# A change to a kernel

A Trainium2 kernel in Tile for eight cores. Each change is traced through the code before it is run; then its result is given, and at the end why.

## The inputs

From the reference program:

~~~python
D_MODEL = 2048
BATCH = 1
SEQ = 256
DEPTH = 1
F32 = jnp.float32
CHUNK = 64
N_META = 16
N_MIXERS = 3
CONV_WIDTH = 31
MLA_HEADS = D_MODEL // 128
MLA_Q_LORA = D_MODEL // 4
MLA_KV_LORA = D_MODEL // 8
MLA_NOPE = 128
MLA_ROPE = 64
MLA_V = 128
ROPE_THETA = 10000.0
Q_BLOCK = 128
HGRN_HEAD_DIM = 128
HGRN_HEADS = D_MODEL // HGRN_HEAD_DIM
HGRN_BLOCK = 16
N_EXPERTS = 32
N_GROUPS = 4
EXPERTS_PER_GROUP = N_EXPERTS // N_GROUPS
TOP_K = 2
EXPERT_FF = D_MODEL // 4
MOE_BLOCK = 256
DEEPNORM_ALPHA = (2 * DEPTH) ** 0.25
DEEPNORM_BETA = (8 * DEPTH) ** -0.25
N_CONV_LAYERS = len(range(0, DEPTH, N_MIXERS))
N_MLA_LAYERS = len(range(1, DEPTH, N_MIXERS))
N_HGRN_LAYERS = len(range(2, DEPTH, N_MIXERS))
LN_EPS = 1e-5
RMS_EPS = 1e-6
kernel_name = 'hybrid_chunk_causal_conv_mla_hgrn2_moe'
~~~

The reference program's inputs, by name, type and shape, before any split over the cores:

~~~text
x: bfloat16 [1, 256, 2048]
meta_tokens: bfloat16 [16, 2048]
ln_mix_g: bfloat16 [1, 2048]
ln_mix_b: bfloat16 [1, 2048]
ln_ffn_g: bfloat16 [1, 2048]
ln_ffn_b: bfloat16 [1, 2048]
conv_pw1_w: bfloat16 [1, 2048, 4096]
conv_pw1_b: bfloat16 [1, 4096]
conv_dw_w: bfloat16 [1, 31, 2048]
conv_dw_b: bfloat16 [1, 2048]
conv_ln_g: bfloat16 [1, 2048]
conv_ln_b: bfloat16 [1, 2048]
conv_pw2_w: bfloat16 [1, 2048, 2048]
conv_pw2_b: bfloat16 [1, 2048]
mla_wdq: bfloat16 [0, 2048, 512]
mla_q_norm_g: bfloat16 [0, 512]
mla_wuq: bfloat16 [0, 512, 3072]
mla_wdkv: bfloat16 [0, 2048, 320]
mla_kv_norm_g: bfloat16 [0, 256]
mla_wukv: bfloat16 [0, 256, 4096]
mla_wo: bfloat16 [0, 2048, 2048]
hgrn_w_in: bfloat16 [0, 2048, 8192]
hgrn_lb_logits: bfloat16 [1, 2048]
hgrn_norm_g: bfloat16 [0, 128]
hgrn_wo: bfloat16 [0, 2048, 2048]
router_w: bfloat16 [2048, 32]
router_b: bfloat16 [32]
moe_w_gate: bfloat16 [1, 32, 2048, 512]
moe_w_up: bfloat16 [1, 32, 2048, 512]
moe_w_down: bfloat16 [1, 32, 512, 2048]
~~~

## The kernel

This version passes the check below. Lines that stand in the diff are not repeated here, as marked.

~~~python
import contextlib
from concourse import bass, mybir
BF = mybir.dt.bfloat16
F32 = mybir.dt.float32
AF = mybir.ActivationFunctionType
ALU = mybir.AluOpType
AX = mybir.AxisListType
CORES = ("core_a", "core_b", "hbm")
D = 2048
T = 256
L = 272
NM = 16
KT = 16
W = 31
FF = 512
C = 64
ALPHA = 2.0 ** 0.25
# ... lines 18 to 29 stand in the diff
        self.at += -(-n // 32) * 32
        return t
def input_shard_spec():
    return {
        "conv_dw_w": (None, None, CORES),
        "conv_dw_b": (None, CORES),
        "conv_ln_g": (None, CORES),
        "conv_ln_b": (None, CORES),
        "conv_pw2_w": (None, None, CORES),
        "conv_pw2_b": (None, CORES),
        "moe_w_gate": (None, CORES, None, None),
        "moe_w_up": (None, CORES, None, None),
        "moe_w_down": (None, CORES, None, None),
    }
def kernel(tc, ins, outs):
    nc = tc.nc
    V, S, G, PE, SP = nc.vector, nc.scalar, nc.gpsimd, nc.tensor, nc.sync
    out = outs[0]
    with (
        tc.sbuf_pool(name="keep", bufs=1) as keep,
        tc.sbuf_pool(name="wa", bufs=NA) as wa,
        tc.sbuf_pool(name="moe", bufs=2) as moe,
        tc.psum_pool(name="ps", bufs=8) as psum,
        contextlib.ExitStack() as outer,
# ... lines 54 to 62 stand in the diff
        identb = keep.tile([128, 128], BF, name="identb")
# ... lines 64 to 74 stand in the diff
        bsel = keep.tile([4, 128], BF, name="bsel")
        vec4 = keep.tile([4, 4, 512], BF, name="vec4")
        lnv = keep.tile([128, 4, 512], BF, name="lnv")
        gcon = keep.tile([128, 32], F32, name="gcon")
        bcon = keep.tile([128, 32], F32, name="bcon")
# ... lines 80 to 86 stand in the diff
        xt = keep.tile([128, KT, 4 * C], BF, name="xt")
        G.memset(identf[:], 0.0)
        G.affine_select(out=identf[:], in_=identf[:], compare_op=ALU.not_equal, fill=1.0, base=0,
# ... lines 90 to 101 stand in the diff
                cc.wait_inc(cc.sems[i], inc, acquire=[acq if acq is not None else dst])
            chunk_no = [0]
            def chunk(src):
                i = chunk_no[0] % (NA + NB)
                chunk_no[0] += 1
                wt = (wa if i < NA else wb).tile([128, 512], BF, tag="w", name=f"w{chunk_no[0]}")
                SP.dma_start(out=wt[:], in_=src)
                return wt
            if True:
                cl = outer.enter_context(tc.sbuf_pool(name="cl", bufs=1))
                conv, late = Bump(cl), Bump(cl)
                early_cm = tc.sbuf_pool(name="early", bufs=1)
                early = early_cm.__enter__()
                xin = early.tile([128, 2, D], BF, name="xin")
                meta = early.tile([NM, D], BF, name="meta")
                w1 = early.tile([128, KT, 2, 256], BF, name="w1")
                w2 = conv.tile([128, KT, 256], BF, name="w2")
                sm = early.tile([104, 128], BF, name="sm")
                rw = conv.tile([128, KT, 32], BF, name="rw")
                gb2 = conv.tile([128, 2, KT], BF, name="gb2")
# ... lines 122 to 131 stand in the diff
                            out=w1[:, kk * 4:(kk + 1) * 4, ag, :],
# ... lines 133 to 151 stand in the diff
                        in_=ins["x"][0, :, bass.ds(pid * 256, 256)].rearrange("(s t p) f -> t s p f", t=2, p=16)[t])
                SP.dma_start(out=b2[:], in_=ins["conv_pw2_b"][0, :].partition_broadcast(128))
                SP.dma_start(out=rw[:], in_=ins["router_w"][:, :].rearrange("(p k) e -> p k e", k=KT))
                SP.dma_start(out=rwo[:], in_=ins["router_w"][bass.ds(pid * 256, 256), :].rearrange("(c p) e -> p c e", p=128))
                SP.dma_start(out=gb2[:, 0], in_=ins["ln_mix_g"][0, :].rearrange("(p k) -> p k", k=KT))
                SP.dma_start(out=gb2[:, 1], in_=ins["ln_mix_b"][0, :].rearrange("(p k) -> p k", k=KT))
                SP.dma_start(out=rbias[:], in_=ins["router_b"][:].partition_broadcast(128))
                for i, n in enumerate(["ln_mix_g", "ln_mix_b", "ln_ffn_g", "ln_ffn_b"]):
                    SP.dma_start(out=vec4[:, i, :], in_=ins[n][0, :].rearrange("(b f) -> b f", f=512))
                G.memset(upper[:], 0.0)
# ... lines 162 to 174 stand in the diff
                    tp = ps(f"tp{g0}", (128, 3, L), BF)
# ... lines 176 to 203 stand in the diff
                    V.scalar_tensor_tensor(out=u[:, c, 14:14 + L], in0=p1[0][c][:], scalar=cst[:, 62 + c:63 + c],
# ... lines 205 to 236 stand in the diff
                    for t in range(2):
                        PE.matmul(pbb[:, q, t * 128:(t + 1) * 128], lhsT=cs[:, q, t:t + 1].to_broadcast([128, 128]),
                                  rhs=identf[:], start=(q == 0 and t == 0), stop=True, skip_group_check=True)
# ... lines 240 to 245 stand in the diff
                for c in range(2):
                    gsc, bsc = cst[:, 68 + c:69 + c], cst[:, 70 + c:71 + c]
                    S.activation(sg2[:, c], dlt[:, c], AF.Sigmoid, bias=bsc, scale=gsc)
                    V.tensor_scalar(out=dlt[:, c], in0=dlt[:, c], scalar1=gsc, scalar2=bsc, op0=ALU.mult, op1=ALU.add)
                    V.tensor_tensor(out=act[:, c].rearrange("q (t s p) -> q s t p", t=2, p=16),
# ... lines 251 to 256 stand in the diff
                gmix = cst[:, 72:88]
                gown = conv.tile([128, 2], F32, name="gown")
                V.tensor_copy(gown[:], cst[:, bass.ds(pidv * 2 + 72, 2)])
                for c in range(2):
                    V.tensor_scalar(out=grw[:, c], in0=rwo[:, c], scalar1=gown[:, c:c + 1], scalar2=None, op0=ALU.mult)
                pg = ps("pgcon", (128, 2, 32))
                for i in range(2):
                    for k in range(KT):
                        PE.matmul(pg[:, i], lhsT=gb2[:, i, k:k + 1].to_broadcast([128, 128]), rhs=rw[:, k, :],
# ... lines 266 to 271 stand in the diff
                V.tensor_reduce(out=red16[:], in_=identf[:].rearrange("m (r p) -> m p r", p=16), axis=AX.X, op=ALU.add)
                for t in range(2):
                    V.tensor_copy(red[:, t, t * 16:(t + 1) * 16], red16[:])
                    V.tensor_copy(own[:, t, t * 16:(t + 1) * 16], identb[:, bass.ds(pidv * 16, 16)])
                q32 = conv.tile([128, 32], F32, name="q32")
                V.tensor_reduce(out=q32[:], in_=identf[:].rearrange("m (b j) -> m j b", j=32), axis=AX.X, op=ALU.add)
                V.tensor_copy(quad[:].rearrange("m (b j) -> m b j", j=32), q32[:].unsqueeze(1).to_broadcast([128, 4, 32]))
                for i in range(4):
                    pl = ps(f"plnv{i}")
                    PE.matmul(pl[:], lhsT=bsel[:], rhs=vec4[:, i, :], start=True, stop=True)
# ... lines 282 to 288 stand in the diff
                        lh = every1[:, k // 2, k % 2, t * 128:(t + 1) * 128]
                        PE.matmul(pm[:], lhsT=lh, rhs=w2[:, k, :], start=(k == 0), stop=(k == KT - 1))
# ... lines 291 to 297 stand in the diff
                    hT = conv.tile([128, 2, 128], F32, name=f"hT{t}")
                    S.copy(hT[:], ph[:])
                    pl = ps(f"plog{t}", (128, 32))
# ... lines 301 to 362 stand in the diff
                ml = late.tile([128, 2, 4], BF, name="ml")
                gl = late.tile([128, 2, 4], F32, name="gl")
                V.tensor_copy(ml[:], oh1[:].rearrange("p t g e -> p t (g e)")[:, :, bass.ds(pidv * 4, 4)])
                V.tensor_tensor(out=gl[:], in0=sc[:].rearrange("p t g e -> p t (g e)")[:, :, bass.ds(pidv * 4, 4)],
                                in1=gmx[:].unsqueeze(2).to_broadcast([128, 2, 4]), op=ALU.mult)
                pp = ps("ppos", (128, 2, 4))
                PE.matmul(pp[:], lhsT=upper[:], rhs=ml[:], start=True, stop=False, skip_group_check=True)
                PE.matmul(pp[:, 1], lhsT=onesb[:], rhs=ml[:, 0], start=False, stop=True, skip_group_check=True)
                pos = late.tile([128, 2, 4], F32, name="pos")
                V.tensor_scalar(out=pos[:], in0=ml[:], scalar1=-1000.0, scalar2=1000.0, op0=ALU.mult, op1=ALU.add)
                V.tensor_tensor(out=pos[:], in0=pos[:], in1=pp[:], op=ALU.add)
                selm = late.tile([128, 2, 4, C], BF, name="selm")
                sgm = late.tile([128, 2, 4, C], BF, name="sgm")
# ... lines 376 to 382 stand in the diff
                    if k % 2 == 0:
                        V.tensor_scalar(out=xt[:, k], in0=px[:], scalar1=cst[:, 72 + k:73 + k], scalar2=cst[:, 88 + k:89 + k],
# ... lines 385 to 401 stand in the diff
                                PE.matmul(pe[:, gu, j], lhsT=wt[:, j * 128:(j + 1) * 128], rhs=xt[:, k, e * C:(e + 1) * C],
                                          start=(k == 0 and gu == 0 and j == 0), stop=(k == KT - 1), skip_group_check=True)
                    sgx = moe.tile([128, 4, C], F32, name="sgx")
                    ht = late.tile([128, 4, C], BF, name=f"ht{e}")
                    S.activation(sgx[:], pe[:, 0], AF.Sigmoid)
                    V.tensor_tensor(out=sgx[:], in0=sgx[:], in1=pe[:, 0], op=ALU.mult)
                    V.tensor_tensor(out=ht[:], in0=sgx[:], in1=pe[:, 1], op=ALU.mult)
                    hts.append(ht)
                pz = ps("pz")
                for b in range(4):
                    for t in range(2):
                        PE.matmul(pz[b * 32:(b + 1) * 32, :], lhsT=own[:, t, :], rhs=z[:, t, b * 512:(b + 1) * 512],
                                  start=(t == 0), stop=(t == 1), tile_position=(0, 32 * b))
                V.tensor_tensor(out=base[:], in0=pz[:], in1=lnv[:, 0], op=ALU.mult)
                V.tensor_tensor(out=base[:], in0=base[:], in1=lnv[:, 1], op=ALU.add)
                V.tensor_scalar(out=base[:], in0=base[:], scalar1=ALPHA, scalar2=None, op0=ALU.mult)
                fin = ps("fin")
                for b in range(4):
                    ys = []
                    for pr in range(2):
                        py = ps(f"py{b}{pr}")
                        for k in range(4):
                            for h in range(2):
                                e = 2 * pr + h
                                wt = chunk(ins["moe_w_down"][0, e, k * 128:(k + 1) * 128, b * 512:(b + 1) * 512])
                                PE.matmul(py[h * C:(h + 1) * C, :], lhsT=hts[e][:, k, :], rhs=wt[:], start=(k == 0),
                                          stop=(k == 3), tile_position=(0, h * C), skip_group_check=True)
                        y = moe.tile([128, 512], BF, name=f"y{pr}")
                        if pr == 0:
                            S.copy(y[:], py[:])
                        else:
                            V.tensor_copy(y[:], py[:])
                        ys.append(y)
                    yp = late.tile([128, 2, 512], BF, name=f"yp{b}")
                    for t in range(2):
                        pq = ps(f"pq{b}{t}")
                        for pr in range(2):
                            PE.matmul(pq[:], lhsT=sgt[:, pr, t, :], rhs=ys[pr][:], start=(pr == 0), stop=(pr == 1))
                        if t == 0:
# ... lines 441 to 447 stand in the diff
                f = late.tile([128, 512], F32, name="f")
                fsq = late.tile([128, 512], F32, name="fsq")
                fst = late.tile([128, 2], F32, name="fst")
                V.scalar_tensor_tensor(out=f[:], in0=fin[:], scalar=1.0, in1=base[:], op0=ALU.mult, op1=ALU.add,
                                       accum_out=fst[:, 0:1])
                S.activation(fsq[:], f[:], AF.Square, accum_out=fst[:, 1:2])
                pf = ps("pf", (128, 2))
                PE.matmul(pf[:], lhsT=quad[:], rhs=fst[:], start=True, stop=True)
                fm = late.tile([128, 2], F32, name="fm")
                fr = late.tile([128, 1], F32, name="fr")
                V.tensor_scalar(out=fm[:], in0=pf[:], scalar1=1.0 / D, scalar2=None, op0=ALU.mult)
                V.tensor_tensor(out=fr[:], in0=fm[:, 0:1], in1=fm[:, 0:1], op=ALU.mult)
                V.tensor_tensor(out=fr[:], in0=fm[:, 1:2], in1=fr[:], op=ALU.subtract)
                V.tensor_scalar(out=fr[:], in0=fr[:], scalar1=LN_EPS, scalar2=None, op0=ALU.add)
                G.tensor_tensor(out=fr[:], in0=fr[:], in1=mhalf[:, 0:1], op=ALU.pow)
# ... lines 463 to 469 stand in the diff
                        out=out[0].rearrange("(s j) (b f) -> b j s f", j=32, f=512)[b],
                        in_=every3[b * 32:(b + 1) * 32, :, :],
                    )
~~~

## The check

Each version is built for the chip and then run in the instruction-level simulator with its race detector on. The run must end, and the outputs must be finite and agree with the reference within bounds. A version can fail by a data race, a semaphore race, a deadlock, NaN or inf, wrong values, a read of memory that it has not written, or a refusal by the build. The simulator fills memory that was never written with NaN and refuses most reads of bytes that still belong to an earlier tile. Tile gives a tile its slot at its first write; tiles of one tag take their slots in the order in which the code first writes them, while other ready work may be reordered; a deadlock over slots is found when the kernel is built.

## Change 1, to the kernel above

~~~diff
--- before.py
+++ after.py
@@ -18,12 +18,11 @@
 LN_EPS = 1e-5
 NA = 44
 NB = 52
-MSG = 162
 class Bump:
     def __init__(self, pool):
         self.pool, self.at = pool, 0
     def tile(self, shape, dtype, name):
-        n = 4 if dtype == F32 else 2
+        n = 2 if dtype == BF else 4
         for x in shape[1:]:
             n *= x
         t = self.pool.tile(shape, dtype, name=name, offset=self.at)
@@ -54,9 +53,10 @@
     ):
         def ps(name, shape=(128, 512), dt=F32):
             return psum.tile(list(shape), dt, tag="ps", name=name)
-        every0 = keep.tile([8, 512], F32, name="every0")
+        every0 = keep.tile([128, 8, 4], F32, name="every0")
         every1 = keep.tile([128, 8, 2, T], BF, name="every1")
-        every2 = keep.tile([128, 8, 2, MSG], F32, name="every2")
+        everyh = [keep.tile([128, 8, T], BF, name=f"everyh{t}") for t in range(2)]
+        every2 = keep.tile([128, 8, 2, 34], F32, name="every2")
         rc = [keep.tile([128, 2, 512], BF, name=f"rc{b}") for b in range(4)]
         every3 = keep.tile([128, 8, 512], BF, name="every3")
         cst = keep.tile([128, 104], F32, name="cst")
@@ -64,11 +64,9 @@
         identf = keep.tile([128, 128], F32, name="identf")
         onesb = keep.tile([128, 128], BF, name="onesb")
         mhalf = keep.tile([128, 2], F32, name="mhalf")
-        onesf = keep.tile([8, 128], F32, name="onesf")
         upper = keep.tile([128, 128], BF, name="upper")
         iota_s = keep.tile([128, C], F32, name="iota_s")
-        key8 = keep.tile([128, 8], F32, name="key8")
-        key4 = keep.tile([128, 4], F32, name="key4")
+        iota8 = keep.tile([128, 8], F32, name="iota8")
         red = keep.tile([128, 2, 32], BF, name="red")
         own = keep.tile([128, 2, 32], BF, name="own")
         quad = keep.tile([128, 128], F32, name="quad")
@@ -80,7 +78,8 @@
         rbias = keep.tile([128, 32], BF, name="rbias")
         grw = keep.tile([128, 2, 32], F32, name="grw")
         hres = keep.tile([128, 2, T], F32, name="hres")
-        msg = keep.tile([128, 2, MSG], F32, name="msg")
+        msh = keep.tile([128, 2, T], BF, name="msh")
+        msf = keep.tile([128, 2, 34], F32, name="msf")
         base = keep.tile([128, 512], F32, name="base")
         z = keep.tile([128, 2, D], BF, name="z")
         sgt = keep.tile([128, 2, 2, 128], BF, name="sgt")
@@ -90,12 +89,13 @@
                         pattern=[[-1, 128]], channel_multiplier=1)
         V.tensor_copy(identb[:], identf[:])
         V.memset(onesb[:], 1.0)
-        V.memset(onesf[:], 1.0)
+        wide = keep.tile([128, 512], BF, name="wide")
+        V.memset(wide[:], 0.0)
         G.memset(mhalf[:], -0.5)
         with tc.collective(
             replica_groups=[list(range(8))],
-            shared_outs=[every0[:], every1[:], every2[:], *[r[:] for r in rc], every3[:]],
-            sems=8,
+            shared_outs=[every0[:], every1[:], everyh[0][:], everyh[1][:], every2[:], *[r[:] for r in rc], every3[:]],
+            sems=10,
         ) as cc:
             def send(i, dst, src, acq=None, **kw):
                 inc = cc.remote_dma_broadcast_einops(dst, src, remote_sem=cc.sems[i], **kw)
@@ -122,10 +122,20 @@
                 rwo = conv.tile([128, 2, 32], BF, name="rwo")
                 xres = conv.tile([128, 2, T], BF, name="xres")
                 b2 = conv.tile([128, T], BF, name="b2")
-                SP.dma_start(out=xin[:, 0], in_=ins["x"][0, 0:128, :])
-                SP.dma_start(out=xin[:, 1], in_=ins["x"][0, 128:256, :])
-                SP.dma_start(out=meta[:], in_=ins["meta_tokens"][:, :])
                 pid = SP.partition_id()
+                S.dma_start(out=xin[:, 0], in_=ins["x"][0, 0:128, :])
+                S.dma_start(out=xin[:, 1], in_=ins["x"][0, 128:256, :])
+                S.dma_start(out=meta[:], in_=ins["meta_tokens"][:, :])
+                for c in range(2):
+                    S.dma_start(out=sm[c * 31:(c + 1) * 31, :], in_=ins["conv_dw_w"][0, :, c * 128:(c + 1) * 128])
+                for ag in range(2):
+                    SP.dma_start(out=sm[62 + 2 * ag:64 + 2 * ag, :],
+                                 in_=ins["conv_pw1_b"][0, bass.ds(pid * 256 + ag * D, 256)].rearrange("(c p) -> c p", p=128))
+                S.dma_start(out=sm[66:68, :], in_=ins["conv_dw_b"][0, :].rearrange("(c p) -> c p", p=128))
+                S.dma_start(out=sm[68:70, :], in_=ins["conv_ln_g"][0, :].rearrange("(c p) -> c p", p=128))
+                S.dma_start(out=sm[70:72, :], in_=ins["conv_ln_b"][0, :].rearrange("(c p) -> c p", p=128))
+                S.dma_start(out=sm[72:88, :], in_=ins["ln_mix_g"][0, :].rearrange("(c p) -> c p", p=128))
+                S.dma_start(out=sm[88:104, :], in_=ins["ln_mix_b"][0, :].rearrange("(c p) -> c p", p=128))
                 for kk in range(4):
                     for ag in range(2):
                         SP.dma_start(
@@ -133,19 +143,9 @@
                             in_=ins["conv_pw1_w"][0, kk * 512:(kk + 1) * 512, bass.ds(pid * 256 + ag * D, 256)].rearrange(
                                 "(k p) f -> p k f", p=128),
                         )
-                pida = S.partition_id()
-                for c in range(2):
-                    S.dma_start(out=sm[c * 31:(c + 1) * 31, :], in_=ins["conv_dw_w"][0, :, c * 128:(c + 1) * 128])
-                for ag in range(2):
-                    S.dma_start(out=sm[62 + 2 * ag:64 + 2 * ag, :],
-                                in_=ins["conv_pw1_b"][0, bass.ds(pida * 256 + ag * D, 256)].rearrange("(c p) -> c p", p=128))
-                S.dma_start(out=sm[66:68, :], in_=ins["conv_dw_b"][0, :].rearrange("(c p) -> c p", p=128))
-                S.dma_start(out=sm[68:70, :], in_=ins["conv_ln_g"][0, :].rearrange("(c p) -> c p", p=128))
-                S.dma_start(out=sm[70:72, :], in_=ins["conv_ln_b"][0, :].rearrange("(c p) -> c p", p=128))
-                S.dma_start(out=sm[72:88, :], in_=ins["ln_mix_g"][0, :].rearrange("(c p) -> c p", p=128))
-                S.dma_start(out=sm[88:104, :], in_=ins["ln_mix_b"][0, :].rearrange("(c p) -> c p", p=128))
-                SP.dma_start(out=w2[:, 0:8], in_=ins["conv_pw2_w"][0, 0:1024, :].rearrange("(k p) f -> p k f", p=128))
-                SP.dma_start(out=w2[:, 8:16], in_=ins["conv_pw2_w"][0, 1024:2048, :].rearrange("(k p) f -> p k f", p=128))
+                for kk in range(4):
+                    SP.dma_start(out=w2[:, kk * 4:(kk + 1) * 4],
+                                 in_=ins["conv_pw2_w"][0, kk * 512:(kk + 1) * 512, :].rearrange("(k p) f -> p k f", p=128))
                 for t in range(2):
                     SP.dma_start(
                         out=xres[:, t],
@@ -162,13 +162,17 @@
                 G.affine_select(out=upper[:], in_=upper[:], compare_op=ALU.is_gt, fill=1.0, base=1,
                                 pattern=[[-1, 128]], channel_multiplier=1)
                 G.iota(iota_s[:], pattern=[[1, C]], base=0, channel_multiplier=0, allow_small_or_imprecise_dtypes=True)
-                G.iota(key8[:], pattern=[[-1, 8]], base=8, channel_multiplier=0, allow_small_or_imprecise_dtypes=True)
-                G.iota(key4[:], pattern=[[-1, 4]], base=4, channel_multiplier=0, allow_small_or_imprecise_dtypes=True)
+                G.iota(iota8[:], pattern=[[1, 8]], base=0, channel_multiplier=0, allow_small_or_imprecise_dtypes=True)
                 G.memset(bsel[:], 1.0)
                 G.affine_select(out=bsel[:], in_=bsel[:], compare_op=ALU.is_ge, fill=0.0, base=0,
                                 pattern=[[1, 128]], channel_multiplier=-32)
                 G.affine_select(out=bsel[:], in_=bsel[:], compare_op=ALU.is_ge, fill=0.0, base=31,
                                 pattern=[[-1, 128]], channel_multiplier=32)
+                pwarm = ps("pwarm")
+                sgd = early.tile([128, 1], F32, name="sgd")
+                S.activation(sgd[:], mhalf[:, 0:1], AF.Sigmoid)
+                for i in range(6):
+                    PE.matmul(pwarm[:], lhsT=onesb[:], rhs=wide[:], start=True, stop=True)
                 xT = early.tile([128, KT, L], BF, name="xT")
                 for g0 in range(0, KT, 3):
                     n = min(3, KT - g0)
@@ -176,28 +180,36 @@
                     for i in range(n):
                         k = g0 + i
                         cs = slice(k * 128, (k + 1) * 128)
-                        PE.transpose(tp[:, i, 0:16], meta[:, cs], identb[0:16, 0:16])
                         PE.transpose(tp[:, i, 16:144], xin[:, 0, cs], identb[:])
                         PE.transpose(tp[:, i, 144:272], xin[:, 1, cs], identb[:])
+                        PE.transpose(tp[:, i, 0:16], meta[:, cs], identb[0:16, 0:16])
                     if (g0 // 3) % 2 == 0:
                         V.tensor_copy(xT[:, g0:g0 + n, :], tp[:, 0:n, :])
                     else:
                         S.copy(xT[:, g0:g0 + n, :], tp[:, 0:n, :])
-                tps = ps("tps", (128, 104), BF)
-                PE.transpose(tps[:], sm[:], identb[0:104, 0:104])
-                V.tensor_copy(cst[:], tps[:])
+                    if g0 == 3:
+                        tps = ps("tps", (128, 104), BF)
+                        PE.transpose(tps[:], sm[:], identb[0:104, 0:104])
+                        V.tensor_copy(cst[:], tps[:])
                 dg = early.tile([128, 2 * W, 128], BF, name="dg")
                 for j in range(2 * W):
-                    eng = G if j % 3 == 2 else V
-                    eng.tensor_scalar(out=dg[:, j, :], in0=identb[:], scalar1=cst[:, j:j + 1], scalar2=None, op0=ALU.mult)
+                    dj, sj = dg[:, j, :], cst[:, j:j + 1]
+                    if j % 8 in (2, 6):
+                        G.tensor_scalar(out=dj, in0=identb[:], scalar1=sj, scalar2=None, op0=ALU.mult)
+                    elif j % 8 in (0, 4):
+                        S.activation(dj, identb[:], AF.Copy, scale=sj)
+                    else:
+                        V.tensor_scalar(out=dj, in0=identb[:], scalar1=sj, scalar2=None, op0=ALU.mult)
                 u = early.tile([128, 2, 14 + L], BF, name="u")
                 G.memset(u[:, :, 0:14], 0.0)
                 p1 = [[ps(f"p1_{ag}{c}", (128, L)) for c in range(2)] for ag in range(2)]
-                for k in range(KT):
-                    for ag in range(2):
-                        for c in range(2):
-                            PE.matmul(p1[ag][c][:], lhsT=w1[:, k, ag, c * 128:(c + 1) * 128], rhs=xT[:, k, :],
-                                      start=(k == 0), stop=(k == KT - 1))
+                lag = 5
+                for kk in range(KT + lag):
+                    for c, k in ((0, kk), (1, kk - lag)):
+                        if 0 <= k < KT:
+                            for ag in range(2):
+                                PE.matmul(p1[ag][c][:], lhsT=w1[:, k, ag, c * 128:(c + 1) * 128], rhs=xT[:, k, :],
+                                          start=(k == 0), stop=(k == KT - 1))
                 sg = early.tile([128, 2, L], F32, name="sg")
                 for c in range(2):
                     S.activation(sg[:, c], p1[1][c][:], AF.Sigmoid, bias=cst[:, 64 + c:65 + c])
@@ -205,32 +217,31 @@
                                            in1=sg[:, c], op0=ALU.add, op1=ALU.mult)
                 v = conv.tile([128, 2, T], F32, name="v")
                 vv = conv.tile([128, 2, 2, T], BF, name="vv")
-                pst = ps("pst", (1, 512))
+                pst = ps("pst", (128, 2, 2))
                 for c in range(2):
                     pc = ps(f"pc{c}", (128, T))
                     for j in range(W):
                         PE.matmul(pc[:], lhsT=dg[:, c * W + j, :], rhs=u[:, c, j:j + T], start=(j == 0), stop=(j == W - 1))
+                    S.activation(vv[:, c, 1], pc[:], AF.Square, bias=cst[:, 66 + c:67 + c])
                     V.tensor_scalar(out=v[:, c], in0=pc[:], scalar1=cst[:, 66 + c:67 + c], scalar2=None, op0=ALU.add)
-                    S.activation(vv[:, c, 0], pc[:], AF.Identity, bias=cst[:, 66 + c:67 + c])
-                    S.activation(vv[:, c, 1], pc[:], AF.Square, bias=cst[:, 66 + c:67 + c])
-                for c in range(2):
-                    PE.matmul(pst[:], lhsT=onesb[:, 0:1], rhs=vv[:, c], start=(c == 0), stop=(c == 1))
+                    V.tensor_copy(vv[:, c, 0], v[:, c])
+                    for q in (1, 0):
+                        for t in range(2):
+                            PE.matmul(pst[:, q, t:t + 1], lhsT=vv[:, c, q, t * 128:(t + 1) * 128], rhs=onesb[:, 0:1],
+                                      start=(c == 0 and q == 1 and t == 0), stop=(c == 1), skip_group_check=True)
                 early_cm.__exit__(None, None, None)
                 wb = outer.enter_context(tc.sbuf_pool(name="wb", bufs=NB, reuse_waits="tile"))
-                srow = conv.tile([1, 512], F32, name="srow")
-                V.tensor_copy(srow[:], pst[:])
-                send(0, every0[:], srow[:], repeat="R p f -> S (R p) f")
-                pb = ps("pb", (128, 2, 2))
-                for q in range(2):
-                    for t in range(2):
-                        PE.matmul(pb[:, q, t:t + 1], lhsT=every0[:, q * T + t * 128:q * T + (t + 1) * 128],
-                                  rhs=onesf[:, 0:1], start=(q == 0 and t == 0), stop=True, skip_group_check=True)
+                srow = conv.tile([128, 4], F32, name="srow")
+                V.tensor_copy(srow[:], pst[:].rearrange("p q t -> p (q t)"))
+                send(0, every0[:], srow[:], repeat="R p f -> S p R f")
+                css = conv.tile([128, 4], F32, name="css")
+                V.tensor_reduce(out=css[:], in_=every0[:].rearrange("p r f -> p f r"), axis=AX.X, op=ALU.add)
                 cs = conv.tile([128, 2, 2], F32, name="cs")
                 cv = conv.tile([128, 2], F32, name="cv")
-                V.tensor_scalar(out=cs[:], in0=pb[:], scalar1=1.0 / D, scalar2=None, op0=ALU.mult)
-                V.tensor_tensor(out=cv[:], in0=cs[:, 0], in1=cs[:, 0], op=ALU.mult)
-                V.tensor_tensor(out=cv[:], in0=cs[:, 1], in1=cv[:], op=ALU.subtract)
-                V.tensor_scalar(out=cv[:], in0=cv[:], scalar1=LN_EPS, scalar2=None, op0=ALU.add)
+                V.tensor_scalar(out=cs[:, 0], in0=css[:, 0:2], scalar1=1.0 / D, scalar2=None, op0=ALU.mult)
+                V.tensor_tensor(out=cv[:], in0=css[:, 0:2], in1=css[:, 0:2], op=ALU.mult)
+                V.scalar_tensor_tensor(out=cv[:], in0=css[:, 2:4], scalar=float(D), in1=cv[:], op0=ALU.mult, op1=ALU.subtract)
+                V.tensor_scalar(out=cv[:], in0=cv[:], scalar1=1.0 / D / D, scalar2=LN_EPS, op0=ALU.mult, op1=ALU.add)
                 G.tensor_tensor(out=cs[:, 1], in0=cv[:], in1=mhalf[:], op=ALU.pow)
                 pbb = ps("pbb", (128, 2, T))
                 for q in range(2):
@@ -240,6 +251,7 @@
                 dlt = conv.tile([128, 2, T], F32, name="dlt")
                 for c in range(2):
                     V.tensor_tensor(out=dlt[:, c], in0=v[:, c], in1=pbb[:, 0], op=ALU.subtract)
+                for c in range(2):
                     V.tensor_tensor(out=dlt[:, c], in0=dlt[:, c], in1=pbb[:, 1], op=ALU.mult)
                 act = conv.tile([128, 2, T], BF, name="act")
                 sg2 = conv.tile([128, 2, T], F32, name="sg2")
@@ -251,6 +263,8 @@
                                     in0=dlt[:, c].rearrange("q (s t p) -> q s t p", t=2, p=16),
                                     in1=sg2[:, c].rearrange("q (s t p) -> q s t p", t=2, p=16), op=ALU.mult)
                 send(1, every1[:], act[:], repeat="R p c t -> S p R c t")
+                for i in range(12):
+                    PE.matmul(pwarm[:], lhsT=act[:, 0, 0:128], rhs=wide[:], start=True, stop=True)
                 for t in range(2):
                     V.scalar_tensor_tensor(out=hres[:, t], in0=xres[:, t], scalar=ALPHA, in1=b2[:], op0=ALU.mult, op1=ALU.add)
                 pidv = V.partition_id()
@@ -266,6 +280,8 @@
                                   start=(k == 0), stop=(k == KT - 1))
                 V.tensor_copy(gcon[:], pg[:, 0])
                 V.tensor_copy(bcon[:], pg[:, 1])
+                for c in range(2):
+                    V.scalar_tensor_tensor(out=grw[:, c], in0=gcon[:], scalar=-1.0 / D, in1=grw[:, c], op0=ALU.mult, op1=ALU.add)
                 V.memset(red[:], 0.0)
                 V.memset(own[:], 0.0)
                 red16 = conv.tile([128, 16], F32, name="red16")
@@ -282,7 +298,6 @@
                     S.copy(lnv[:, i], pl[:])
                 hp = conv.tile([128, 2, T], F32, name="hp")
                 hsq = conv.tile([128, 2, T], F32, name="hsq")
-                msf = msg[:, :, 128:162]
                 for t in range(2):
                     pm = ps(f"pm{t}", (128, T))
                     for k in range(KT):
@@ -291,7 +306,8 @@
                     V.scalar_tensor_tensor(out=hp[:, t], in0=pm[:], scalar=1.0, in1=hres[:, t], op0=ALU.mult, op1=ALU.add,
                                            accum_out=msf[:, t, 0:1])
                     S.activation(hsq[:, t], hp[:, t], AF.Square, accum_out=msf[:, t, 1:2])
-                    V.tensor_copy(msg[:, t, 0:128].bitcast(BF), hp[:, t])
+                    V.tensor_copy(msh[:, t], hp[:, t])
+                    send(2 + t, everyh[t][:], msh[:, t], repeat="R p f -> S p R f")
                     ph = ps(f"ph{t}", (128, 2, 128))
                     for c in range(2):
                         PE.transpose(ph[:, c], hp[:, t, c * 128:(c + 1) * 128], identf[:])
@@ -301,62 +317,61 @@
                     for c in range(2):
                         PE.matmul(pl[:], lhsT=hT[:, c], rhs=grw[:, c], start=(c == 0), stop=(c == 1))
                     V.tensor_copy(msf[:, t, 2:34], pl[:])
-                send(2, every2[:], msg[:], repeat="R p t f -> S p R t f")
+                send(4, every2[:], msf[:], repeat="R p t f -> S p R t f")
             if True:
-                st = late.tile([128, 2, 34], F32, name="st")
-                V.tensor_reduce(out=st[:], in_=every2[:, :, :, 128:162].rearrange("p r t f -> p t f r"),
-                                axis=AX.X, op=ALU.add)
-                mean = late.tile([128, 2], F32, name="mean")
+                sst = late.tile([128, 2, 2], F32, name="sst")
+                raw = late.tile([128, 2, 32], F32, name="raw")
+                V.tensor_reduce(out=sst[:], in_=every2[:, :, :, 0:2].rearrange("p r t f -> p t f r"), axis=AX.X, op=ALU.add)
                 rstd = late.tile([128, 2], F32, name="rstd")
                 tm = late.tile([128, 2], F32, name="tm")
-                V.tensor_scalar(out=mean[:], in0=st[:, :, 0], scalar1=1.0 / D, scalar2=None, op0=ALU.mult)
-                V.tensor_tensor(out=tm[:], in0=mean[:], in1=mean[:], op=ALU.mult)
-                V.scalar_tensor_tensor(out=rstd[:], in0=st[:, :, 1], scalar=1.0 / D, in1=tm[:], op0=ALU.mult, op1=ALU.subtract)
-                V.tensor_scalar(out=rstd[:], in0=rstd[:], scalar1=LN_EPS, scalar2=None, op0=ALU.add)
-                G.tensor_tensor(out=rstd[:], in0=rstd[:], in1=mhalf[:], op=ALU.pow)
+                nmr = late.tile([128, 2], F32, name="nmr")
+                V.tensor_tensor(out=tm[:], in0=sst[:, :, 0], in1=sst[:, :, 0], op=ALU.mult)
+                V.scalar_tensor_tensor(out=tm[:], in0=sst[:, :, 1], scalar=float(D), in1=tm[:], op0=ALU.mult, op1=ALU.subtract)
+                V.tensor_scalar(out=tm[:], in0=tm[:], scalar1=1.0 / D / D, scalar2=LN_EPS, op0=ALU.mult, op1=ALU.add)
+                G.tensor_tensor(out=rstd[:], in0=tm[:], in1=mhalf[:], op=ALU.pow)
+                V.tensor_reduce(out=raw[:], in_=every2[:, :, :, 2:34].rearrange("p r t f -> p t f r"), axis=AX.X, op=ALU.add)
                 lg = late.tile([128, 2, 32], F32, name="lg")
                 sc = late.tile([128, 2, 4, 8], F32, name="sc")
                 sel = late.tile([128, 2, 4, 8], F32, name="sel")
-                t1 = late.tile([128, 2, 4, 8], F32, name="t1")
                 oh1 = late.tile([128, 2, 4, 8], F32, name="oh1")
                 oh2 = late.tile([128, 2, 4, 8], F32, name="oh2")
-                mx1 = late.tile([128, 2, 4], F32, name="mx1")
-                mx2 = late.tile([128, 2, 4], F32, name="mx2")
-                kx = late.tile([128, 2, 4], F32, name="kx")
+                m8 = late.tile([128, 2, 4, 8], F32, name="m8")
+                i8 = late.tile([128, 2, 4, 8], mybir.dt.uint32, name="i8")
+                gs = late.tile([128, 2, 8], F32, name="gs")
+                g8 = late.tile([128, 2, 8], F32, name="g8")
+                gi = late.tile([128, 2, 8], mybir.dt.uint32, name="gi")
+                goh = late.tile([128, 2, 4], F32, name="goh")
                 gmx = late.tile([128, 2], F32, name="gmx")
-                for t in range(2):
-                    V.tensor_scalar(out=lg[:, t], in0=gcon[:], scalar1=mean[:, t:t + 1], scalar2=None, op0=ALU.mult)
-                V.tensor_tensor(out=lg[:], in0=st[:, :, 2:34], in1=lg[:], op=ALU.subtract)
-                for t in range(2):
-                    V.scalar_tensor_tensor(out=lg[:, t], in0=lg[:, t], scalar=rstd[:, t:t + 1], in1=bcon[:], op0=ALU.mult,
+                G.memset(gs[:], -1e30)
+                for t in range(2):
+                    V.scalar_tensor_tensor(out=lg[:, t], in0=raw[:, t], scalar=rstd[:, t:t + 1], in1=bcon[:], op0=ALU.mult,
                                            op1=ALU.add)
+                V.scalar_tensor_tensor(out=nmr[:], in0=sst[:, :, 0], scalar=-1.0 / D, in1=rstd[:], op0=ALU.mult, op1=ALU.mult)
                 S.activation(sc[:].rearrange("p t g e -> p t (g e)"), lg[:], AF.Sigmoid)
                 V.tensor_tensor(out=sel[:].rearrange("p t g e -> p t (g e)"), in0=sc[:].rearrange("p t g e -> p t (g e)"),
                                 in1=rbias[:].unsqueeze(1).to_broadcast([128, 2, 32]), op=ALU.add)
                 for t in range(2):
-                    V.tensor_scalar(out=z[:, t].rearrange("p (r f) -> p r f", r=8), in0=every2[:, :, t, 0:128].bitcast(BF),
-                                    scalar1=mean[:, t:t + 1], scalar2=rstd[:, t:t + 1], op0=ALU.subtract, op1=ALU.mult)
+                    S.activation(z[:, t], everyh[t][:].rearrange("p r f -> p (r f)"), AF.Identity, bias=nmr[:, t:t + 1],
+                                 scale=rstd[:, t:t + 1])
                 def b8(a):
                     return a.unsqueeze(3).to_broadcast([128, 2, 4, 8])
-                key8b = key8[:].unsqueeze(1).unsqueeze(1).to_broadcast([128, 2, 4, 8])
-                def first_max(src, mx, oh):
-                    V.tensor_reduce(out=mx[:], in_=src[:], axis=AX.X, op=ALU.max)
-                    V.tensor_tensor(out=oh[:], in0=src[:], in1=b8(mx[:]), op=ALU.is_equal)
-                    V.tensor_tensor(out=oh[:], in0=oh[:], in1=key8b, op=ALU.mult)
-                    V.tensor_reduce(out=kx[:], in_=oh[:], axis=AX.X, op=ALU.max)
-                    V.tensor_tensor(out=oh[:], in0=key8b, in1=b8(kx[:]), op=ALU.is_equal)
-                first_max(sel, mx1, oh1)
-                V.scalar_tensor_tensor(out=t1[:], in0=oh1[:], scalar=-16.0, in1=sel[:], op0=ALU.mult, op1=ALU.add)
-                first_max(t1, mx2, oh2)
-                V.tensor_tensor(out=mx1[:], in0=mx1[:], in1=mx2[:], op=ALU.add)
-                V.tensor_reduce(out=gmx[:], in_=mx1[:], axis=AX.X, op=ALU.max)
-                key4b = key4[:].unsqueeze(1).to_broadcast([128, 2, 4])
-                V.tensor_tensor(out=mx1[:], in0=mx1[:], in1=gmx[:].unsqueeze(2).to_broadcast([128, 2, 4]), op=ALU.is_equal)
-                V.tensor_tensor(out=mx1[:], in0=mx1[:], in1=key4b, op=ALU.mult)
-                V.tensor_reduce(out=gmx[:], in_=mx1[:], axis=AX.X, op=ALU.max)
-                V.tensor_tensor(out=mx1[:], in0=key4b, in1=gmx[:].unsqueeze(2).to_broadcast([128, 2, 4]), op=ALU.is_equal)
+                for t in range(2):
+                    for g in range(4):
+                        V.max(out=m8[:, t, g], in_=sel[:, t, g])
+                V.tensor_tensor(out=gs[:, :, 0:4], in0=m8[:, :, :, 0], in1=m8[:, :, :, 1], op=ALU.add)
+                for t in range(2):
+                    for g in range(4):
+                        V.max_index(out=i8[:, t, g], in_max=m8[:, t, g], in_values=sel[:, t, g])
+                    V.max(out=g8[:, t], in_=gs[:, t])
+                for t in range(2):
+                    V.max_index(out=gi[:, t], in_max=g8[:, t], in_values=gs[:, t])
+                iota8b = iota8[:].unsqueeze(1).unsqueeze(1).to_broadcast([128, 2, 4, 8])
+                V.tensor_tensor(out=oh1[:], in0=iota8b, in1=b8(i8[:, :, :, 0]), op=ALU.is_equal)
+                V.tensor_tensor(out=oh2[:], in0=iota8b, in1=b8(i8[:, :, :, 1]), op=ALU.is_equal)
+                V.tensor_tensor(out=goh[:], in0=iota8[:, 0:4].unsqueeze(1).to_broadcast([128, 2, 4]),
+                                in1=gi[:, :, 0:1].to_broadcast([128, 2, 4]), op=ALU.is_equal)
                 V.tensor_tensor(out=oh1[:], in0=oh1[:], in1=oh2[:], op=ALU.add)
-                V.tensor_tensor(out=oh1[:], in0=oh1[:], in1=b8(mx1[:]), op=ALU.mult)
+                V.tensor_tensor(out=oh1[:], in0=oh1[:], in1=b8(goh[:]), op=ALU.mult)
                 V.tensor_tensor(out=sc[:], in0=sc[:], in1=oh1[:], op=ALU.mult)
                 V.tensor_reduce(out=gmx[:], in_=sc[:].rearrange("p t g e -> p t (g e)"), axis=AX.X, op=ALU.add)
                 V.reciprocal(gmx[:], gmx[:])
@@ -376,7 +391,14 @@
                 for t in range(2):
                     V.tensor_tensor(out=selm[:, t], in0=iota_s[:].unsqueeze(1).to_broadcast([128, 4, C]),
                                     in1=pos[:, t].unsqueeze(2).to_broadcast([128, 4, C]), op=ALU.is_equal)
-                for k in range(KT):
+                pt = ps("psgt", (128, 2, 2, 128), BF)
+                for t in range(2):
+                    V.tensor_tensor(out=sgm[:, t], in0=selm[:, t], in1=gl[:, t].unsqueeze(2).to_broadcast([128, 4, C]),
+                                    op=ALU.mult)
+                    for pr in range(2):
+                        PE.transpose(pt[:, pr, t], sgm[:, t, 2 * pr:2 * pr + 2, :].rearrange("p e s -> p (e s)"), identb[:])
+                V.tensor_copy(sgt[:], pt[:])
+                def gather(k):
                     px = ps(f"px{k}", (128, 4 * C))
                     for t in range(2):
                         PE.matmul(px[:], lhsT=z[:, t, k * 128:(k + 1) * 128], rhs=selm[:, t], start=(t == 0), stop=(t == 1))
@@ -385,17 +407,15 @@
                                         op0=ALU.mult, op1=ALU.add)
                     else:
                         S.activation(xt[:, k], px[:], AF.Identity, bias=cst[:, 88 + k:89 + k], scale=cst[:, 72 + k:73 + k])
-                pt = ps("psgt", (128, 2, 2, 128), BF)
-                for t in range(2):
-                    V.tensor_tensor(out=sgm[:, t], in0=selm[:, t], in1=gl[:, t].unsqueeze(2).to_broadcast([128, 4, C]),
-                                    op=ALU.mult)
-                    for pr in range(2):
-                        PE.transpose(pt[:, pr, t], sgm[:, t, 2 * pr:2 * pr + 2, :].rearrange("p e s -> p (e s)"), identb[:])
-                V.tensor_copy(sgt[:], pt[:])
                 hts = []
+                ahead = 3
                 for e in range(4):
                     pe = ps(f"pe{e}", (128, 2, 4, C))
-                    for k in range(KT):
+                    for k in range(-ahead if e == 0 else 0, KT):
+                        if e == 0 and k + ahead < KT:
+                            gather(k + ahead)
+                        if k < 0:
+                            continue
                         for gu, nm in enumerate(("moe_w_gate", "moe_w_up")):
                             wt = chunk(ins[nm][0, e, k * 128:(k + 1) * 128, :])
                             for j in range(4):
@@ -441,7 +461,7 @@
                             S.copy(yp[:, t], pq[:])
                         else:
                             V.tensor_copy(yp[:, t], pq[:])
-                    send(3 + b, rc[b][:], yp[:], rearrange="R (S p) t f -> S (R p) t f")
+                    send(5 + b, rc[b][:], yp[:], rearrange="R (S p) t f -> S (R p) t f")
                     for t in range(2):
                         PE.matmul(fin[b * 32:(b + 1) * 32, :], lhsT=red[:, t, :], rhs=rc[b][:, t, :], start=(t == 0),
                                   stop=(t == 1), tile_position=(0, 32 * b), skip_group_check=True)
@@ -463,7 +483,7 @@
                 V.scalar_tensor_tensor(out=f[:], in0=f[:], scalar=fm[:, 0:1], in1=lnv[:, 2], op0=ALU.subtract, op1=ALU.mult)
                 o = late.tile([128, 512], BF, name="o")
                 V.scalar_tensor_tensor(out=o[:], in0=f[:], scalar=fr[:, 0:1], in1=lnv[:, 3], op0=ALU.mult, op1=ALU.add)
-                send(7, every3[:], o[:], repeat="R p f -> S p R f")
+                send(9, every3[:], o[:], repeat="R p f -> S p R f")
                 for b in range(4):
                     eng = SP if b % 2 == 0 else S
                     eng.dma_start(
~~~

### Trace

1. The diff, in order.
- `MSG` goes; `Bump.tile` counts 4 bytes for any dtype but BF.
- `every0` becomes [128,8,4]; `everyh[0..1]` are new; `every2` shrinks to 34 columns.
- `onesf`, `key8`, `key4` and `msg` go; `iota8`, `msh`, `msf` and `wide` come; `sems` is 10.
- The x, meta and small loads move to the S queue, `pw1_b` to SP; w2 loads in four parts.
- `pwarm` (tag "ps") and `sgd` are new; the transposes, `tps` and `p1` loops are reordered, and `dg` is split over G, S and V.
- Conv statistics go through `pst` (128,2,2), `srow` [128,4] and `css`.
- Twelve matmuls are added after `send(1)`; `grw` has the mean term folded in.
- `send(2+t)` and `send(4)` replace the old `send(2)`; later sends become 5..8 and 9.
- Routing uses `V.max` and `V.max_index`; `z` is computed on S; the px work moves into the e=0 loop.

2. Are removed names still read? `pida`, `onesf`, `msg`, `st`, `mean`, `t1`, `mx1`, `kx` and `key8` had their readers inside replaced hunks. `gmx` stays, and its reader `gl` finds it reciprocated. `pid = SP.partition_id()` now comes before its first use for `sm[62+2*ag...]`. Rows of `sm`: 0-61, 62-65, 66-71, 72-87 and 88-103, all 104 written.

3. Space. Keep: every0 2048 to 128, everyh +8192, every2 20736 to 2176, msg 1296 to 1024+272, onesf −512, wide +1024. The sum falls by about 11.8 KB. `conv` drops about 2 KB at `srow`. `late` gains under 0.5 KB. No pressure arises.

4. Can `pwarm` block the "ps" slots? Its first write is at the start and its last only after `act`. If slots were handed out in strict rotation, the ninth tile, `p1_00`, would wait for `pwarm`, which waits for `act`, which needs `p1_00`. Slots, however, come from a free pool at first write. Worst demand: pwarm, four p1, pc0, pst, pc1 make eight, and the p1 tiles are released by the sg/u operations without needing a new slot. The tp tiles and `tps` each end in a copy that needs no further slot. No cycle forms, although seven slots are left for most of the first half.

5. Operands of `pwarm`: `onesb` and `wide` are memset by V; output is 128 by 512 F32, one bank, start=True each time. The later twelve use `act[:, 0, 0:128]`, fully written before the send. Nobody reads the result. `sgd` reads `mhalf`, memset by G.

6. `p1` with lag 5: kk=0 does c=0,k=0; kk=5 does c=0,k=5 and c=1,k=0; kk=20 does c=1,k=15. Each of the four tiles sees k=0..15 in order, in its own bank. `dg`: j%8 in (2,6) goes to G, (0,4) to S, the rest to V, so all 62 are written. The S form is a Copy with a per-partition scale pointer, an operand ACTIVATE takes per the Trainium skill's ScalarE page.

7. `pst` accumulation. Four columns share a bank; start is set only for c=0,q=1,t=0. Per the Trainium skill's PSUM page, that clears the bits of the whole bank on the written quadrants, so q=1,t=1 and q=0 find clear bits and overwrite; c=1 adds. Could a q=0 matmul run before the start? `vv[:,c,0]` comes from V and `vv[:,c,1]` from S, so readiness might invert. Accesses to one bank within one tensor keep queue order, and matmuls complete in program order. The first four come from c=0, issued q=1 first. Closed.

8. Values: lhsT is channels by 128 tokens and rhs a ones column, so column (q,t) holds token sums. `srow` is sum t0, sum t1, sq t0, sq t1. The broadcast fills every0[:,R,:], and the reduction over R gives `css`. cv = D·sq − s², times 1/D² plus eps, equals sq/D − mean² + eps. `cs[:,0]` is the mean and `cs[:,1]` the power, the layout `pbb` reads.

9. Semaphores: 0, 1, 2 and 3 (2+t), 4, 5..8 (5+b), 9; ten sems, each used once, so no two sends share a count. The destinations are separate tiles: everyh[0], everyh[1], every2. Each `wait_inc` acquires its dst. Sources `msh[:,0]` and `msh[:,1]` are written once. Could cores block each other? send(3) depends on pm1 and `hres`, local once send(1) has arrived, and all cores run one order. No cycle.

10. Folded mean: `grw` − gcon/D, and `gcon` is equal on all partitions since lhsT is a broadcast column. Summed over cores, raw = h·g·rw − mean·gcon. Then lg = raw·rstd + bcon, as before. The update follows both its `grw` and `gcon` producers. `msf` columns 0, 1 and 2:34 are all written for each t.

11. z: Identity of h·rstd + nmr, with nmr = −sum/D·rstd. everyh row order (r f) gives column r·256+f, the model order.

12. Late tiles over conv tiles: sst through gi end below about 2.4 KB, under `w2` (8192 bytes), last read by pm1. `G.memset(gs[:], -1e30)` depends on no data and may be ready early; would it hold G? It waits for w2's release, and w2's readers need G only for steps earlier in the code, so Tile takes it when the slot is free. Columns 4:8 of `gs` are thus written, and V writes 0:4 over them under a tracked dependency.

13. Routing by hand: `V.max` of 8 inputs gives sorted maxima; columns 0 and 1 add to the group score. `max_index` gives 8 uint32 positions; 0 and 1 become the two one-hots against iota8 0..7, exact in fp32. `gi[:,:,0]` picks a group in 0..3 because the pad is −1e30. The one-hots are masked by `goh` expanded over e. i8 and gi take 4 bytes under the changed `Bump`, so no overlap. Is a uint32 in1 beside an fp32 in0 legal? The VectorE page says integer operands are converted to fp32; no bitwise op is mixed in.

14. Gather: k=−3, −2, −1 make px0..2; k=0 makes px3; k=12 makes px15; k=13..15 make none. xt[:,k] is always written before the matmuls of k. `pe0` keeps one start at k=0. Live slots are pe0 and a few px tiles, whose evacuations need no slot. sgm and `pt` now come first; their inputs are ready by then.

15. Weighing: nothing in the printed lines breaks. The riskiest new access is the single-start accumulation in `pst`, closed by `start=(c == 0 and q == 1 and t == 0)` with in-order matmuls in one bank; next is the long-lived `pwarm`, closed by free-pool slots. Remaining doubt lies in builder rules for `max_index` and the uint32 comparison. The forecast is a pass.

Verdict before the run: it passes the check (chance of passing: 79 in 100).

### Result

The version passed the check.

## Why change 1 passed

A near version deadlocked:

~~~text
concourse.bass_interp.DeadlockException: Deadlock detected!
Tile w97_1432 (needed by I-1433, InstDMACopy from kernel.py::108) is waiting for a slot of tag 'w' of pool 'wa' (bufs=44); all of that tag's slots are held by w10_860, w11_870, w12_876, w13_886, w14_892, w15_902, w16_908, w17_918, w18_924, w19_934, w1_790, w20_940, w21_950, w22_956, w23_966, w24_972, w25_982, w26_988, w27_994, w28_1000, w29_1006, w2_796, w30_1012, w31_1018, w32_1024, w33_1036, w34_1042, w35_1048, w36_1054, w37_1060, w38_1066, w39_1072, w3_806, w40_1078, w41_1084, w42_1090, w43_1096, w44_1102, w4_812, w5_822, w6_828, w7_838, w8_844, w9_854.
[cut]
~~~

From that version to this one:

~~~diff
--- before.py
+++ after.py
@@ -23,5 +23,5 @@
         self.pool, self.at = pool, 0
     def tile(self, shape, dtype, name):
-        n = 4 if dtype == F32 else 2
+        n = 2 if dtype == BF else 4
         for x in shape[1:]:
             n *= x
~~~

The weak place is the byte count in `Bump.tile`. The new `i8` and `gi` are `mybir.dt.uint32`, and `n = 2 if dtype == BF else 4` reserves 4 bytes an element: 256 and 64 bytes. The near version differs only in `n = 4 if dtype == F32 else 2`, which reserves 128 and 32. There `gs` and `g8`, 64 bytes each, would fill the second half of `i8`, and `goh`, 32 bytes, the second half of `gi`.

The `goh` case closes a cycle by itself. The `is_equal` writing `goh` also reads `gi[:, :, 0:1]`: its first write needs bytes that `gi` gives up only after that read. The group one-hot `goh`, the masking of `oh1` by it and everything behind them then never become ready, so no expert matmul frees a weight tile.

That fits the message. `NA + NB` is 96, so `w97` is the first chunk to return to `wa`, whose 44 slots `w1` to `w44` still hold. The printed part of the message names only weight tiles, so the `gi`/`goh` pair is likely, not shown. That a slot is taken at first write comes from the check's description; that it is held until the last access is how Tile releases a tile. In the printed lines the old kernel gave `Bump` only F32 and BF tiles, which the old line counted correctly.

On a chip. No chip run of this version is shown, and a pass in the simulator leaves that open.

The trace in hindsight. The forecast was right. Step 13 decided it: "i8 and gi take 4 bytes under the changed `Bump`, so no overlap". Step 15 nevertheless ranked `pst` and `pwarm` as riskiest; the near run shows the byte count was a real hazard.

Step 3 is false: "every2 20736 to 2176". The old size is 8·2·162·4 = 10368. Hence "falls by about 11.8 KB" is false too: the listed changes sum to −1408 bytes, or −1424 with the key tiles replaced by `iota8`.

Step 1 is false in one point: it has the small loads move to the S queue. The `sm` loads were all on S before the change; only the x and meta loads moved to S, and `conv_pw1_b` moved to SP.

Step 4's free-pool account of "ps" and step 12's account of when Tile issues the `gs` memset are assumptions about the scheduler; the pass shows no deadlock arose. Step 7's "Closed" rests on one more, that the `pst` matmuls enter the TensorE queue in code order. The pass also settles step 15's doubt over `max_index` and the uint32 comparison for the build and simulator only.

To carry over. When a change brings a new dtype into a hand-made offset allocator, compute each such tile's reserved bytes against its real bytes, and check whether an instruction reads one tile while first writing the neighbour that would overlap it.
